# A change to a kernel

A Trainium2 kernel in raw Bass. Each change is traced through the code before it is run; then its result is given, and at the end why.

## The inputs

From the reference program:

~~~python
D_MODEL = 1024
BATCH = 1
SEQ = 512
DEPTH = 1
D_MIX = D_MODEL
D_LRU = D_MIX // 2
D_CONV = D_MIX - D_LRU
LRU_HEADS = 8
LRU_HEAD_DIM = D_LRU // LRU_HEADS
LRU_CONV_WIDTH = 4
LRU_C = 8.0
LRU_A_MIN = 0.9
LRU_A_MAX = 0.999
CONV_GROUPS = 8
CONV_GROUP_DIM = D_CONV // CONV_GROUPS
CONF_KERNEL = 31
PEER_HEADS = 8
PEER_N_KEYS = 128
PEER_N_EXPERTS = PEER_N_KEYS ** 2
PEER_D_QUERY = 256
PEER_HALF = PEER_D_QUERY // 2
PEER_TOPK = 16
PEER_BLOCK = 128
EPS = 1e-6
DEPTH_2 = 2
N_A_LAYERS = (DEPTH_2 + 1) // 2
N_B_LAYERS = DEPTH_2 - N_A_LAYERS
HEAD_DIM = 64
N_HEADS = D_MODEL // HEAD_DIM
N_KV = 4
GQA_R = N_HEADS // N_KV
KV_DIM = N_KV * HEAD_DIM
NUM_BUCKETS = 32
MAX_DISTANCE = 2048
CMP_BLOCK = 32
CMP_STRIDE = 16
CMP_HIDDEN = 256
SEL_BLOCK = 64
SEL_TOPN = 8
SEL_Q_CHUNK = 16
FORCE_BONUS = 100.0
WIN = 256
BAND_BLOCK = 128
DILATIONS = ((128, 1), (512, 4), (2048, 16))
N_DIL = len(DILATIONS)
FFN_HIDDEN = -(-8 * D_MODEL // (3 * 256)) * 256
RMS_EPS = 1e-6
def setup_inputs(seed=0):
    out = dict(first_inputs(seed))
    for name, value in second_inputs(seed + 1).items():
        if name != "x":
            out[name + "_2"] = value
    return out
def setup_inputs(seed=0):
    import zlib
    import numpy as np
    out = dict(_drawn_inputs(seed))
    spreads = {}
    factors = {'lru_b_rg': 6.112,
     'lru_b_ig': 5.395,
     'beta_lru': 2.999,
     'beta_conv': 2.772,
     'a_b_gate_2': 3.275,
     'a_pe_k_2': 8.0,
     'kv_norm_2': 4.103}
    for name, (base, spread) in spreads.items():
        noise = np.random.default_rng([zlib.crc32(name.encode()), seed]).standard_normal(out[name].shape)
        drawn = base * np.exp(spread * noise) if base else spread * noise
        out[name] = __import__('jax').numpy.asarray(drawn.astype(out[name].dtype))
    for name, factor in factors.items():
        out[name] = (out[name] * factor).astype(out[name].dtype)
    return out
~~~

## The kernel

This version passes the check below. Parts that the changes do not touch are left out, as marked.

~~~python
from contextlib import ExitStack
import numpy as np
import concourse.bass as bass
from concourse import mybir
P = 128
ALU = mybir.AluOpType
ACT = mybir.ActivationFunctionType
F32 = mybir.dt.float32
F32R = mybir.dt.float32r
I32 = mybir.dt.int32
U32 = mybir.dt.uint32
AX_X = mybir.AxisListType.X
T = 512
TT = T // P
D = 1024
# ... lines 16 to 20 left out
PH, NKEY, TOPK = 8, 128, 16
SLOTS = PH * TOPK
HP = 2 * PH
NH, DH, NKV = 16, 64, 4
# ... lines 25 to 27 left out
NCMP = (T - 32) // 16 + 1
# ... lines 29 to 55 left out
RING = 4
# ... lines 57 to 66 left out
PAIR = 2
GROUPS = TOPK // PAIR
ROWRING = 4
NROWCHUNK = -(-ROWLEN // 512)
NCONST = 5 * P + TOPK + 1
NORMS = (("mix", DK), ("conv", LK), ("lru", LK), ("ffn", DK), ("fin1", DK), ("a_mix", DK), ("a_ffn", DK),
# ... lines 73 to 79 left out
class Steps:
    def __init__(self, eng, sem):
        self.eng, self.sem, self.base, self.k = eng, sem, 0, 0
    def do(self, ins):
        ins.then_inc(self.sem, 1)
        self.k += 1
    def settle(self, apart=None):
        self.eng.wait_ge(self.sem, self.base + self.k)
        if apart:
            apart(self.eng)
    def loop(self, start, end, per):
        return StepLoop(self, start, end, per)
class StepLoop:
    def __init__(self, steps, start, end, per):
        self.s, self.start, self.end, self.per = steps, start, end, per
    def __enter__(self):
        self.before = self.s.base, self.s.k
# ... lines 97 to 104 left out
def program(nc, t):
    with ExitStack() as ctx:
        def sb(name, shape, dtype=F32):
            return ctx.enter_context(nc.sbuf_tensor(name, shape, dtype))
        def sem(name):
            return ctx.enter_context(nc.semaphore(name))
        ps = ctx.enter_context(nc.psum_tensor("ps", [P, 8, 512], F32))
# ... lines 112 to 127 left out
        ident = consts[:, 0:P]
# ... lines 129 to 131 left out
        iota16 = consts[:, 4 * P:4 * P + TOPK]
        eps = consts[:, 4 * P + TOPK:4 * P + TOPK + 1]
        flip = consts[:, 4 * P + TOPK + 1:]
        class Region:
            def __init__(self, at=0):
                self.at = at
            def take(self, *shape):
                size = int(np.prod(shape))
                ap = arena[:, self.at:self.at + size]
                self.at += size
                assert self.at <= ARENA, self.at
                names = "abcd"[:len(shape)]
                if len(shape) > 1:
                    ap = ap.rearrange(f"p ({' '.join(names)}) -> p {' '.join(names)}",
                                      **dict(zip(names[:-1], shape[:-1])))
                return ap
        def col(name, k=0):
            return vec[:, VEC[name] + k:VEC[name] + k + 1]
        def bank(b):
            return ps[:, b, :]
# ... lines 152 to 158 left out
        gw = m.take(4 * LK, P)
        rgate = m.take(2, LK, T)
        igate = m.take(2, LK, T)
        tanh_la = m.take(2, LK, T)
        wrk = m.take(2, LK, T)
        lamw = m.take(6, 2 * LK)
        onehot = tanh_la.rearrange("p a b c -> p (a b c)")[:, 0:ROWLEN]
        rowbuf = wrk.rearrange("p a b c -> p (a b c)")[:, 0:ROWLEN]
# ... lines 167 to 181 stand in the diff
        topv, topi, topif = e.take(2, TOPK), e.take(2, TOPK).bitcast(U32), e.take(2, TOPK)
        bestv, pos = e.take(TOPK), e.take(TOPK).bitcast(U32)
        posab, posf = e.take(2, TOPK).bitcast(U32), e.take(2, TOPK)
# ... lines 185 to 192 stand in the diff
        hg = a.take(2, 2, 2, 2 * NCMP)
        kcmp = a.take(2, NCMP)
        vcmp = a.take(256)
        gateA = a.take(TT, 3 * NH)
        w2 = a.take(2, 2, DH)
        pe2 = a.take(2, CMP_POS)
        wg = a.take(DK, 3 * NH)
        after = a.at
# ... lines 201 to 221 left out
        x_in, vec_in, const_in, gw_in, onehot_in, rel_in = (sem(x) for x in (
            "x_in", "vec_in", "const_in", "gw_in", "onehot_in", "rel_in"))
        w_landed = [sem(f"w_landed{j}") for j in range(RING)]
        unit_done = sem("unit_done")
        tile_drained = sem("tile_drained")
        split_hi, split_lo = sem("split_hi"), sem("split_lo")
        n_split_hi, n_split_lo = sem("n_split_hi"), sem("n_split_lo")
        gated_ready, hid_hi_ready, hid_ready = sem("gated_ready"), sem("hid_hi_ready"), sem("hid_ready")
        sq_ready, ms_ready, std_ready, n_ready = sem("sq_ready"), sem("ms_ready"), sem("std_ready"), sem("n_ready")
        dve_step, act_step = sem("dve_step"), sem("act_step")
        rel_neg, row_ready, row_copied, rows_stored = sem("rel_neg"), sem("row_ready"), sem("row_copied"), sem("rows_stored")
        gw_zero, pads, gb_in = sem("gw_zero"), sem("pads"), sem("gb_in")
        sigb_ready, glu_ready, xpad_ready, gelug_ready, xc_ready = (sem(x) for x in (
            "sigb_ready", "glu_ready", "xpad_ready", "gelug_ready", "xc_ready"))
        gates_ready, gates_read, a_ready, w_ready, root_ready = (sem(x) for x in (
            "gates_ready", "gates_read", "a_ready", "w_ready", "root_ready"))
        lam_in, lam_e, lam_u, lam_ln, lam_c = (sem(x) for x in ("lam_in", "lam_e", "lam_u", "lam_ln", "lam_c"))
        ylru_ready, conv_ready, mean_ready, cen_ready, censq_ready, var_ready, cstd_ready, cn_ready, yconv_ready = (
            sem(x) for x in ("ylru_ready", "conv_ready", "mean_ready", "cen_ready", "censq_ready", "var_ready",
                             "cstd_ready", "cn_ready", "yconv_ready"))
        out_done = sem("out_done")
# ... lines 243 to 258 left out
        def norm_root(act, name):
            act.wait_ge(ms_ready, norm_index[name] + 1)
            act.activation(std[:, :], bank(4), ACT.Sqrt, bias=eps).then_inc(std_ready, 1)
        def norm_mean(pe, name, ones):
            for k in range(dict(NORMS)[name]):
                pe.wait_ge(sq_ready, squared[name] + k + 1)
                mm = pe.matmul(bank(4), ones, sq[:, k, :], start=k == 0, stop=k == dict(NORMS)[name] - 1)
            mm.then_inc(ms_ready, 1)
# ... lines 267 to 269 left out
        def norm_scale(dve, step, name, src, gain, dst, again=False, split=False):
# ... lines 271 to 274 left out
            for k in range(len(src)):
                dve.scalar_tensor_tensor(out=dst[k], in0=src[k], scalar=col(gain, k), in1=rstd[:, :],
                                         op0=ALU.mult, op1=ALU.mult).then_inc(n_ready, 1)
# ... lines 278 to 284 left out
        def stream(pe, name, rhs, after=None):
# ... lines 286 to 288 left out
            def body(i, first=False):
                for j in range(RING):
# ... lines 291 to 296 left out
                    for k in range(kt):
                        mm = pe.matmul(bank(j // 2 if two else j), ring[:, j, k * P:(k + 1) * P],
                                       rhs[k + kt * (j % 2) if two else k],
                                       start=k == 0 and not (two and j % 2), stop=k == kt - 1 and not (two and not j % 2))
                    mm.then_inc(unit_done, 1)
# ... lines 302 to 322 left out
        def act_stage(act, name, norm, *drains):
            _, units, kt = next(s for s in STREAM if s[0] == name)
            u0, rounds = FIRST_UNIT[name], units // RING
            def hi(i, no):
                j = no % RING
                act.wait_ge(w_landed[j], 16 * (u0 // RING + 1 + i + no // RING))
                act.wait_ge(unit_done, u0 + RING * i + no - 1)
                act.copy(w_hi[:, j % 2, 0:kt * P], ring[:, j, 0:kt * P]).then_inc(split_hi, 1)
            def body(i, drain, last=False):
# ... lines 332 to 341 left out
            for (start, drain), end in zip(drains, ends):
                with act.Fori(start, end) as i:
                    body(i, drain)
            body(rounds - 1, drain, last=True)
# ... lines 346 to 349 left out
        def stream_split(pe, name, hi, lo):
            _, units, kt = next(s for s in STREAM if s[0] == name)
            o0, c0, two = FIRST_TILE[name], split_units[name], kt == 11
            with pe.Fori(0, units // RING) as i:
                for j in range(RING):
# ... lines 355 to 359 left out
                    for k in range(kt):
                        x, cols = k + kt * (j % 2) if two else k, slice(k * P, (k + 1) * P)
                        for part, (w, r) in enumerate(((w_hi, hi), (w_hi, lo), (w_lo, hi))):
                            mm = pe.matmul(bank(j // 2 if two else j), w[:, j % 2, cols], r[:, x, :],
                                           start=k == 0 and part == 0 and not (two and j % 2),
                                           stop=k == kt - 1 and part == 2 and not (two and not j % 2))
                    mm.then_inc(unit_done, 1)
        def unit_full(eng, name, i, j):
            eng.wait_ge(unit_done, FIRST_UNIT[name] + RING * i + j + 1)
        def add_residual(dve, name):
            kt = next(s for s in STREAM if s[0] == name)[2]
            per, tiles = (2, 2) if kt == 11 else (1, RING)
            with dve.Fori(0, DK // tiles) as i:
                for j in range(tiles):
                    unit_full(dve, name, i, per * j + per - 1)
                    tile = h[:, bass.ds(tiles * i + j, 1), :].rearrange("p a t -> p (a t)")
                    dve.tensor_tensor(tile, bank(j), tile, ALU.add).then_inc(tile_drained, 1)
        def residual_ready(eng, name):
            return lambda k: eng.wait_ge(tile_drained, FIRST_TILE[name] + k + 1)
        def group_std(c):
            return sq[:, LK + c, :]
# ... lines 381 to 390 stand in the diff
        def landings(tt, i, g):
            return 16 * PAIR * ((tt * ROUNDS + i) * (GROUPS // ROWRING) + g // ROWRING + 1)
        def peer_pe(pe):
            norm_mean(pe, "ffn", ones_d)
            pe.wait_ge(n_ready, norm_tiles["ffn"] + DK)
            for q in range(2 * TT):
                if q >= 2:
                    pe.wait_ge(tok_copied, q - 1)
                for j in range(4):
                    tr = pe.transpose(ps[:, 5 + q % 2, P * j:P * j + P], n[:, 4 * (q % 2) + j, P * (q // 2):P * (q // 2) + P],
                                      ident)
                tr.then_inc(tok_turned, 1)
            pe.wait_ge(sk_in, 16)
            pe.wait_ge(tok_copied, 2 * TT)
            def scores(i):
                pe.wait_ge(tile_drained, FIRST_TILE["w_q"] + RING * (i + 1))
                for tt in range(TT):
                    if i:
                        pe.wait_ge(scores_drained, TT * (i - 1) + tt + 1)
                    for j in range(4):
                        mm = pe.matmul(ps[:, 4 + tt, P * j:P * j + P], qT[:, 4 * i + j, P * tt:P * tt + P],
                                       skT[:, 4 * i + j, :], start=True, stop=True)
# ... lines 413 to 425 stand in the diff
            norm_squares(act, "ffn", hs, residual_ready(act, "w_out"))
            norm_root(act, "ffn")
            def exps(i):
                act.wait_ge(ex_ready, i + 1)
                act.activation(ex, ex, ACT.Exp).then_inc(ex_done, 1)
            with act.Fori(0, HP // RING) as i:
                for j in range(RING):
                    unit_full(act, "w_q", i, j)
                    act.copy(qT[:, bass.ds(RING * i + j, 1), :], bank(j)).then_inc(tile_drained, 1)
                for tt in range(TT):
                    act.wait_ge(scores_full, TT * i + tt + 1)
                    act.copy(s_all[:, tt, bass.ds(512 * i, 512)], bank(4 + tt)).then_inc(scores_drained, 1)
                for x in range(2):
                    exps(2 * i + x)
            def gelu(w, g):
                act.wait_ge(dots_ready, GROUPS * w + g + 1)
# ... lines 442 to 451 stand in the diff
            norm_squares(act, "fin1", hs, lambda k: act.wait_ge(peer_added, 2 * TT))
            norm_root(act, "fin1")
        def retrieve(dve, step, tt, i):
            step.do(dve.tensor_copy(scur.rearrange("p a b -> p (a b)"),
                                    s_all[:, bass.ds(tt, 1), bass.ds(2 * NKEY * i, 2 * NKEY)].rearrange("p a b -> p (a b)")))
            step.settle(apart)
            for p in range(2):
                step.do(dve.max(topv[:, p, 0:8], scur[:, p, :]))
# ... lines 460 to 470 left out
            step.do(dve.tensor_tensor(cand, spread(topv[:, 0, :], TOPK),
                                      topv[:, 1, :].unsqueeze(1).broadcast_to([P, TOPK, TOPK]), ALU.add))
# ... lines 473 to 492 left out
            step.do(dve.tensor_tensor(hot, spread(posf, TOPK),
                                      iota16.unsqueeze(1).unsqueeze(1).broadcast_to([P, 2, TOPK, TOPK]), ALU.is_equal))
            step.settle()
            step.do(dve.tensor_tensor(hot, hot, topif.unsqueeze(2).broadcast_to([P, 2, TOPK, TOPK]), ALU.mult))
            step.settle()
            step.do(dve.tensor_reduce(pick, hot, AX_X, ALU.add))
            step.settle()
            dve.scalar_tensor_tensor(out=expert_id[:, bass.ds(tt, 1), bass.ds(TOPK * i, TOPK)].rearrange("p a b -> p (a b)"),
                                     in0=pick[:, 0, :], scalar=float(NKEY), in1=pick[:, 1, :],
                                     op0=ALU.mult, op1=ALU.add).then_inc(ids_ready, 1)
            yield
        RETRIEVE_STEPS = 24
        def gates(dve, step, tt, i):
            dve.wait_ge(ex_done, tt * ROUNDS + i + 1)
            step.do(dve.tensor_reduce(sm[:, 0:1], ex, AX_X, ALU.add))
            step.settle()
            step.do(dve.reciprocal(sm[:, 1:2], sm[:, 0:1]))
            step.settle()
            step.do(dve.tensor_scalar(gate[:, bass.ds(tt, 1), bass.ds(TOPK * i, TOPK)].rearrange("p a b -> p (a b)"),
                                      ex, sm[:, 1:2], None, ALU.mult))
            step.settle(apart)
# ... lines 514 to 546 stand in the diff
                    for _ in retrieve(dve, step, 0, 2 * i + x):
                        pass
                    gates(dve, step, 0, 2 * i + x)
# ... lines 550 to 607 stand in the diff
            with pool.Fori(1, ROUNDS) as i:
                pool.wait_ge(ids_ready, i + 1)
                round_(0, i)
            with pool.Fori(1, TT) as tt:
                with pool.Fori(0, ROUNDS) as i:
                    pool.wait_ge(ids_ready, ROUNDS * tt + ROUNDS)
                    round_(tt, i)
        silu_ready = {x: sem(f"silu_ready_{x}") for x in "ab"}
# ... lines 616 to 623 left out
        def swiglu_act(act, l):
# ... lines 625 to 628 left out
            def silus(i, j):
                if j % 2 == 0:
                    unit_full(act, f"{l}_up", i, j)
                    act.wait_ge(tile_drained, o0 + 4 * i + j - 2)
                    act.activation(silu[:, j // 2, :], bank(j), ACT.Silu).then_inc(silu_ready[l], 1)
            act_stage(act, f"{l}_up", f"{l}_ffn", (0, silus))
            act_stage(act, f"{l}_down", None, (0, None))
        def swiglu_dve(dve, step, l):
            x = "ab".index(l)
            norm_scale(dve, step, f"{l}_ffn", hs, f"{l}_ffn_g", ns, split=True)
            with dve.Fori(0, FK // 2) as i:
                for pr in range(2):
                    no = 2 * i + pr + 1
                    dve.wait_ge(silu_ready[l], no)
                    unit_full(dve, f"{l}_up", i, 2 * pr + 1)
                    dve.tensor_tensor(gated[:, pr, :], silu[:, pr, :], bank(2 * pr + 1), ALU.mult).then_inc(tile_drained, 2)
                    hi, lo = (y[:, bass.ds(2 * i + pr, 1), :].rearrange("p a t -> p (a t)") for y in (hid_hi, hid_lo))
                    dve.wait_ge(tile_drained, FIRST_TILE[f"{l}_up"] + 4 * i + 2 * pr + 2)
                    dve.tensor_copy(hi, gated[:, pr, :]).then_inc(hid_hi_ready, 1)
                    dve.wait_ge(hid_hi_ready, FK * x + no)
# ... lines 649 to 656 left out
        LA.p, LA.pt, LA.tab, LA.q, LA.sm, LA.banks = pA, ptA, tabA, qcurA, smA, 2
        LB.p, LB.pt, LB.tab, LB.q, LB.sm, LB.banks = pB, ptB, tabB, qcurB, smB, 3
        LA.name, LB.name = "a", "b"
        for L in (LA, LB):
            (L.scores_ready, L.bank_read, L.max_ready, L.exp_done, L.probs_ready, L.turned, L.pt_copied, L.pv_done,
             L.q_staged, L.o_drained) = (sem(f"{x}_{L.name}") for x in (
                 "scores_ready", "bank_read", "max_ready", "exp_done", "probs_ready", "turned", "pt_copied", "pv_done",
                 "q_staged", "o_drained"))
            L.tab_in = [sem(f"tab_in_{L.name}{x}") for x in range(2)]
            L.tab_dmas = 3
        def branches(L, gp, half, qt):
            g, lo = 2 * gp + half, 64 * half
            rows = slice(lo, lo + 64)
# ... lines 670 to 701 left out
        STEPS = 2 * TT
# ... lines 703 to 714 left out
        def attn_pe(pe, L, tiles):
# ... lines 716 to 728 left out
            def turn(it, s, gp, nxt):
# ... lines 730 to 732 left out
                for c in range(chunks(L, qt)):
                    no = chunk_no(L, s) + c
                    if no >= 2:
                        pe.wait_ge(L.pt_copied, it * per_pair + no - 1)
                    for x, (at, width, _) in enumerate(bl[4 * c:4 * c + 4]):
                        tr = pe.transpose(ps[0:width, 4 + no % 2, P * x:P * x + P], L.p[:, s % 2, at:at + width], ident)
                    tr.then_inc(L.turned, 1)
            def values(it, s, gp, nxt):
# ... lines 741 to 745 left out
                for x, (_, width, v) in enumerate(bl):
                    mm = pe.matmul(ps[64 * half:64 * half + 64, 6, P * qt:P * qt + P], v,
                                   L.pt[0:width, s % 2, P * x:P * x + P], start=x == 0, stop=x == len(bl) - 1)
                mm.then_inc(L.pv_done, 1)
# ... lines 750 to 765 left out
        def attn_dve(dve, step, L):
            nb = len(branches(L, 0, 0, 0))
            A = L is LA
            per_pair = chunk_no(L, STEPS)
            def row_max(it, s, gp, nxt):
# ... lines 771 to 779 left out
                for x, (bk, c, width, _, _, tab, _) in enumerate(branches(L, g, half, qt)):
                    ins = dve.tensor_tensor_reduce(
# ... lines 782 to 786 left out
                    else:
                        ins.then_inc(L.bank_read, 1)
                dve.wait_ge(L.bank_read, it * (STEPS * L.banks) + L.banks * (s + 1))
                if A:
                    dve.tensor_scalar(L.sm[:, s % 2, 3:6], mx, -1.0, None, ALU.mult).then_inc(L.max_ready, 1)
# ... lines 792 to 794 left out
                dve.tensor_scalar(L.sm[:, s % 2, 3:4], L.sm[:, s % 2, 12:13], -1.0, None,
                                  ALU.mult).then_inc(L.max_ready, 1)
            def normalise(it, s, gp, nxt):
# ... lines 798 to 818 left out
                for x, b_ in enumerate(br):
                    pr = L.p[:, s % 2, at:at + b_[2]]
                    ins = dve.tensor_scalar(pr, pr, inv[:, x:x + 1], None, ALU.mult)
# ... lines 822 to 824 left out
                ins.then_inc(L.probs_ready, 1)
# ... lines 826 to 834 left out
            per = STEPS * (7 if A else 3)
# ... lines 836 to 839 left out
        def attn_act(act, L):
            A = L is LA
            per_pair = chunk_no(L, STEPS)
            def exponentials(it, s, gp, nxt):
# ... lines 844 to 846 left out
                for x, b_ in enumerate(branches(L, g, half, qt)):
                    pr = L.p[:, s % 2, at:at + b_[2]]
                    y = 3 + x if A else 3
                    ins = act.activation(pr, pr, ACT.Exp, bias=L.sm[:, s % 2, y:y + 1],
                                         accum_out=L.sm[:, s % 2, 6 + x:7 + x])
                    at += b_[2]
                ins.then_inc(L.exp_done, 1)
            def copy_turned(it, s, gp, nxt):
# ... lines 855 to 858 left out
                for c in range(chunks(L, qt)):
                    no = chunk_no(L, s) + c
                    act.wait_ge(L.turned, it * per_pair + no + 1)
# ... lines 862 to 864 left out
                    if full:
                        ins = act.copy(dst[:, 0:P * full], src[:, 0:P * full])
                    if full < len(part):
                        w = part[-1][1]
                        ins = act.copy(dst[0:w, P * full:P * full + P], src[0:w, P * full:P * full + P])
                    ins.then_inc(L.pt_copied, 1)
            def drain(it, half):
                rows = slice(64 * half, 64 * half + 64)
                act.wait_ge(L.pv_done, it * STEPS + TT * (half + 1))
                act.copy(attn[rows, bass.ds(it, 1), :].rearrange("p o (a t) -> p (o a) t", a=TT),
                         bank(6)[rows].rearrange("p (a t) -> p a t", a=TT)[:, :, ::-1]).then_inc(L.o_drained, 1)
# ... lines 876 to 889 left out
        def attn_pool(pool, L, src, tiles):
            nb = len(branches(L, 0, 0, 0))
            def stage(it, half):
                rows = slice(64 * half, 64 * half + 64)
# ... lines 894 to 899 left out
            pool.tensor_tensor(mark, held[:, 1:2], held[:, 1:2], ALU.add).then_inc(L.q_staged, 1)
# ... lines 901 to 923 left out
        wg_in, w1_in, w2_in, pe_in, tcmp_in = (sem(x) for x in ("wg_in", "w1_in", "w2_in", "pe_in", "tcmp_in"))
        gl_ready, gl_biased, gate_ready, vt_turned, vt_copied, cin_ready, hc_ready, hg_ready, cmp_ready, cmp_copied = (
            sem(x) for x in ("gl_ready", "gl_biased", "gate_ready", "vt_turned", "vt_copied", "cin_ready", "hc_ready",
                             "hg_ready", "cmp_ready", "cmp_copied"))
        vt_turned_b, vt_copied_b, gate_flipped = sem("vt_turned_b"), sem("vt_copied_b"), sem("gate_flipped")
        def turn_values(pe, src, first, groups, turned, copied):
            for q in range(2 * groups):
# ... lines 931 to 933 left out
                for j in range(4):
                    tt, gp = 2 * tp + j // 2, j % 2
                    tr = pe.transpose(ps[:, 6 + q % 2, P * j:P * j + P], src[:, first[x] + gp, P * tt:P * tt + P], ident)
# ... lines 937 to 947 left out
        def layer_a_pe(pe):
# ... lines 949 to 951 left out
            for tt in range(TT):
                for k in range(DK):
                    mm = pe.matmul(ps[:, 5, 48 * tt:48 * tt + 48], n[:, k, P * tt:P * tt + P], wg[:, k, :],
# ... lines 955 to 961 left out
            for kv in range(2):
                pe.wait_ge(cin_ready, kv + 1)
                for tile in range(2):
                    for p in range(CMP_POS // 2):
                        mm = pe.matmul(ps[:, 2 * kv + tile, 0:NKV * NCMP], w1[:, kv, p, P * tile:P * tile + P],
# ... lines 967 to 975 left out
            for g in range(NKV):
                u, half = divmod(g, 2)
                for tile in range(2):
                    mm = pe.matmul(ps[0:NCMP, 5, 64 * g:64 * g + 64], hg[:, 1, tile, half, NCMP * u:NCMP * u + NCMP],
# ... lines 980 to 1005 left out
        def layer_a_dve(dve, step):
# ... lines 1007 to 1012 left out
            for kv in range(2):
                for g in range(NKV):
                    rows = slice(64 * (g % 2), 64 * (g % 2) + 64)
                    for ab in range(2):
                        ins = dve.tensor_tensor(
# ... lines 1018 to 1084 left out
        def _(sp):
# ... lines 1086 to 1089 left out
            for name, units, kt in STREAM:
# ... lines 1091 to 1095 left out
                def load(i, j, first):
                    if not first:
                        sp.wait_ge(unit_done, u0 + RING * i + j - RING + 1)
                    sp.dma_start(ring[:, j, 0:kt * P],
                                 t[name][bass.ds(RING * i + j, 1)].rearrange("u p c -> p (u c)")).then_inc(w_landed[j], 16)
# ... lines 1101 to 1110 left out
        def _(pe):
# ... lines 1112 to 1133 left out
            for c in range(LK):
# ... lines 1135 to 1137 left out
                pe.matmul(bank(4 + c), ones_g, cacc[:, c, :], start=True, stop=True).then_inc(mean_ready, 1)
            for c in range(LK):
                pe.wait_ge(cen_ready, c + 1)
                pe.wait_ge(censq_ready, c + 1)
                pe.matmul(bank(4 + c), ones_g, sq[:, c, :], start=True, stop=True).then_inc(var_ready, 1)
# ... lines 1143 to 1154 left out
        def _(act):
# ... lines 1156 to 1159 left out
            for c in range(NROWCHUNK):
                act.wait_ge(row_ready, c + 1)
                w = min(512, ROWLEN - 512 * c)
                act.copy(rowbuf[0:NH, 512 * c:512 * c + w], ps[0:NH, 5 + c % 2, 0:w]).then_inc(row_copied, 1)
# ... lines 1164 to 1170 left out
            for c in range(LK):
                act.wait_ge(unit_done, 2 * c + 2)
                act.activation(sigb[:, c, :], bank((2 * c + 1) % 4), ACT.Sigmoid).then_inc(sigb_ready, 1)
            act.wait_ge(pads, 1)
            for c in range(LK):
                act.wait_ge(unit_done, 8 + c + 1)
                act.wait_ge(tile_drained, 8 + c)
                act.copy(xpad[:, c, 2:2 + T], bank(c)).then_inc(tile_drained, 1)
            act.wait_ge(vec_in, 16)
            for c in range(LK):
                act.wait_ge(unit_done, 12 + c + 1)
                act.wait_ge(tile_drained, 12 + c)
                act.activation(gelug[:, c, :], bank(c), ACT.Gelu_apprx_tanh).then_inc(tile_drained, 1)
# ... lines 1184 to 1211 left out
            for c in range(LK):
                act.wait_ge(var_ready, c + 1)
                act.activation(group_std(c), bank(4 + c), ACT.Sqrt, bias=eps).then_inc(cstd_ready, 1)
# ... lines 1215 to 1232 left out
        def _(dve):
# ... lines 1234 to 1245 left out
            dve.scalar_tensor_tensor(out=lamw[:, 0, :], in0=lam, scalar=-1.0, in1=lam, op0=ALU.mult, op1=ALU.max).then_inc(lam_in, 1)
            norm_scale(dve, step, "mix", hs, "mix_g", ns)
            dve.wait_ge(lam_e, 1)
            dve.tensor_scalar(lamw[:, 2, :], lamw[:, 1, :], 1.0, None, ALU.add).then_inc(lam_u, 1)
# ... lines 1250 to 1264 left out
            dve.scalar_tensor_tensor(out=lamw[:, 5, :], in0=lamw[:, 3, :], scalar=-8.0, in1=lamw[:, 0, :],
                                     op0=ALU.mult, op1=ALU.add).then_inc(lam_c, 1)
            for pair in range(2):
                for c in (2 * pair, 2 * pair + 1):
                    dve.wait_ge(sigb_ready, c + 1)
                    dve.tensor_tensor(gpad[:, c, CONF_TAPS // 2:CONF_TAPS // 2 + T], bank((2 * c) % 4), sigb[:, c, :],
                                      ALU.mult).then_inc(tile_drained, 2)
# ... lines 1272 to 1275 left out
                with step.loop(1, CONF_TAPS, 2) as tap:
                    for c in (2 * pair, 2 * pair + 1):
                        step.eng.wait_ge(step.sem, step.base - 1 + c % 2)
# ... lines 1279 to 1290 left out
            for tap in range(1, LRU_TAPS):
                for c in range(LK):
                    dve.wait_ge(dve_step, step.base + before + LK * (tap - 1) + c + 1)
                    ins = dve.scalar_tensor_tensor(out=xc[:, c, :], in0=xpad[:, c, tap:tap + T],
# ... lines 1295 to 1298 left out
                    else:
                        ins.then_inc(xc_ready, 1)
            for c in range(LK):
                dve.wait_ge(mean_ready, c + 1)
                dve.tensor_tensor(cacc[:, c, :], cacc[:, c, :], bank(4 + c), ALU.subtract).then_inc(cen_ready, 1)
            for d in range(2):
# ... lines 1305 to 1311 left out
                dve.scalar_tensor_tensor(out=wrk[:, d], in0=tanh_la[:, d], scalar=-2.0, in1=wrk[:, d],
                                         op0=ALU.mult, op1=ALU.mult).then_inc(w_ready, 1)
# ... lines 1314 to 1324 left out
            dve.tensor_tensor(gelug, gelug, tanh_la[:, 0], ALU.mult).then_inc(ylru_ready, 1)
            for c in range(LK):
# ... lines 1327 to 1329 left out
                dve.tensor_tensor(cacc[:, c, :], cacc[:, c, :], sigb[:, c, :], ALU.mult).then_inc(cn_ready, 1)
# ... lines 1331 to 1369 left out
def bias_onehot():
    out = np.zeros((NBUCKET + 1, ROWLEN), np.float32)
    def put(at, d, ok):
        d, ok = np.asarray(d), np.asarray(ok)
        cols = at + np.arange(len(d))
        out[t5_bucket(np.maximum(d, 0))[ok], cols[ok]] = 1.0
        out[NBUCKET, cols[~ok]] = 1.0
    for name, (top, size, allowed) in ROWS.items():
        d = top - np.arange(size)
        put(ROW_AT[name], d, allowed(d))
    for b in range(16):
        d = (15 - b) - 31 + 16 * (31 - np.arange(CMP_LEN))
        put(ROW_AT["cmp"] + b * CMP_LEN, d, d >= 0)
    return out
def constants():
    c = np.zeros((P, NCONST), np.float32)
    c[:, 0:P] = np.eye(P)
    c[:, P:2 * P] = 1.0 / D
    c[:, 2 * P:3 * P] = 1.0 / DL
    group = np.arange(P) // 64
    c[:, 3 * P:4 * P] = (group[:, None] == group[None, :]) / 64.0
    c[:, 4 * P:4 * P + TOPK] = np.arange(TOPK)
    c[:, 4 * P + TOPK] = EPS
    c[:, 4 * P + TOPK + 1:] = np.eye(P)[::-1]
    return c
def layout(i):
    g = {k: np.asarray(v) for k, v in i.items()}
# ... lines 1397 to 1400 left out
    gw = np.stack([g["lru_w_rg"][0], g["lru_w_ig"][0]], 1).reshape(2, 2, LK, 2, 64, 64)
# ... lines 1402 to 1405 left out
    def down(w):
        return np.ascontiguousarray(np.asarray(w).reshape(2, 11, P, DK, P).transpose(3, 0, 2, 1, 4)
                                    .reshape(2 * DK, P, 11 * P))
    qw = g["b_w_q_2"][0]
    bq = np.concatenate([paired(qw[:, d * D:(d + 1) * D], 1) for d in range(3)], 1)
    kvw = g["kv_w_2"].reshape(D, 3, 2, 256).transpose(0, 2, 1, 3).reshape(D, 1536)
    return {
        "x": np.ascontiguousarray(g["x"][0].reshape(T, DK, P).transpose(2, 1, 0)),
        "consts": constants(), "onehot": bias_onehot(), "rel_bias_2": g["rel_bias_2"],
        "vec": np.ascontiguousarray(np.concatenate([columns(v) for v in vec], 1)),
        "gw": np.ascontiguousarray(gw), "gate_bias": np.ascontiguousarray(g["a_b_gate_2"][0]),
        "w_in": units(g["w_in"][0], pairs + list(range(8))),
# ... lines 1418 to 1424 stand in the diff
        "w1": np.ascontiguousarray(np.stack([g["a_w1_k_2"][0], g["a_w1_v_2"][0]]).reshape(2, 2, CMP_POS // 2, DH, 256)
                                   .transpose(1, 3, 0, 2, 4).reshape(P, 2, CMP_POS // 2, 256)),
        "w2": np.ascontiguousarray(np.stack([g["a_w2_k_2"][0], g["a_w2_v_2"][0]]).reshape(2, 2, P, DH)
                                   .transpose(2, 0, 1, 3)),
        "a_out": units(paired(g["a_w_out_2"][0], 0)),
        "a_up": units(g["ffn_w_up_2"][0], up), "a_down": down(g["ffn_w_down_2"][0]),
        "kv": units(kvw), "b_q": units(bq), "b_out": units(paired(g["b_w_out_2"][0], 0)),
        "b_up": units(g["ffn_w_up_2"][1], up), "b_down": down(g["ffn_w_down_2"][1]),
    }
def kernel(**inputs):
# ... lines 1435 to 1445 left out
    return np.ascontiguousarray(out.transpose(2, 1, 0)).reshape(1, T, D)
~~~

## The check

Each version is built for the chip and then run in the instruction-level simulator with its race detector on. The run must end, and the outputs must be finite and agree with the reference within bounds. A version can fail by a data race, a semaphore race, a deadlock, NaN or inf, wrong values, a read of memory that it has not written, or a refusal by the build. The simulator fills memory that was never written with NaN and refuses most reads of bytes that still belong to an earlier tile.

## Change 1, to the kernel above

~~~diff
--- before.py
+++ after.py
@@ -167,15 +167,17 @@
         relb = m.take(NH)
         e = Region()
         qT = e.take(HP, T)
-        urow = qT.rearrange("p a b -> p (a b)").rearrange("p (s d) -> p s d", s=8)
+        uv_low = qT.rearrange("p a b -> p (a b)").rearrange("p (s d) -> p s d", s=4)
         skT = e.take(HP, NKEY)
         s_all = e.take(TT, HP * NKEY)
-        vrow_odd = e.take(4, D)
-        vrow_even = n[:, :, :].rearrange("p a b -> p (a b)").rearrange("p (s d) -> p s d", s=4)
-        vrow = [x[:, y:y + PAIR, :] for x in (vrow_even, vrow_odd) for y in (0, PAIR)]
+        uv_mid = e.take(2, 2 * D)
+        uv_high = n[:, :, :].rearrange("p a b -> p (a b)").rearrange("p (s d) -> p s d", s=2)
+        uvrow = [uv_low[:, 0:2, :], uv_low[:, 2:4, :], uv_mid, uv_high]
         ntok = sq[:, :, :].rearrange("p a b -> p (a b)").rearrange("p (s d) -> p s d", s=TT)
         ncur = e.take(D)
-        acc = e.take(2, D)
+        acc = e.take(D)
+        zeros = e.take(P)
+        diag = e.take(ROWRING, PAIR, P)
         scur, swork = e.take(2, NKEY), e.take(2, NKEY)
         cand, cwork = e.take(TOPK, TOPK), e.take(TOPK * TOPK)
         hot = e.take(2, TOPK, TOPK)
@@ -185,8 +187,8 @@
         pick, ex, sm = e.take(2, TOPK), e.take(TOPK), e.take(4)
         expert_id = e.take(TT, SLOTS).bitcast(I32)
         gate = e.take(TT, SLOTS)
-        idu, idv = e.take(ROWRING, PAIR).bitcast(I32), e.take(ROWRING, PAIR).bitcast(I32)
-        dots, gel, wslot = e.take(ROWRING, PAIR), e.take(ROWRING, PAIR), e.take(ROWRING, PAIR)
+        ids = e.take(ROWRING, PAIR).bitcast(I32)
+        dots, gel = e.take(ROWRING, PAIR), e.take(ROWRING, PAIR)
         a = Region()
         proj = a.take(20, T)
         vtok = a.take(2, TT, 256)
@@ -381,10 +383,10 @@
         tok_turned, tok_copied, ntok_ready, sk_in, scores_full, scores_drained = (sem(x) for x in (
             "tok_turned", "tok_copied", "ntok_ready", "sk_in", "scores_full", "scores_drained"))
         ex_ready, ex_done, ids_ready, id_copied = (sem(x) for x in ("ex_ready", "ex_done", "ids_ready", "id_copied"))
-        u_landed = [sem(f"u_landed{p}") for p in range(ROWRING)]
-        v_landed = [sem(f"v_landed{p}") for p in range(ROWRING)]
-        dots_ready, gel_ready, v_used = sem("dots_ready"), sem("gel_ready"), sem("v_used")
-        acc_ready, acc_turned, peer_added = sem("acc_ready"), sem("acc_turned"), sem("peer_added")
+        uv_landed = [sem(f"uv_landed{p}") for p in range(ROWRING)]
+        dots_ready, gel_ready, diag_ready, uv_used = (sem(x) for x in ("dots_ready", "gel_ready", "diag_ready", "uv_used"))
+        zeros_ready, acc_full, acc_ready = sem("zeros_ready"), sem("acc_full"), sem("acc_ready")
+        acc_turned, peer_added = sem("acc_turned"), sem("peer_added")
         ROUNDS = PH
         def group_no(tt, i, g):
             return (tt * ROUNDS + i) * GROUPS + g
@@ -413,13 +415,32 @@
                     mm.then_inc(scores_full, 1)
             stream(pe, "w_q", ns, after=scores)
             pe.wait_ge(scores_drained, 4 * TT)
+            def weighted_rows(tt, i):
+                for g in range(GROUPS):
+                    p = g % ROWRING
+                    pe.wait_ge(diag_ready, group_no(tt, i, g) + 1)
+                    for r in range(PAIR):
+                        for q in range(2):
+                            mm = pe.matmul(bank(q), diag[:, p, r, :], uvrow[p][:, r, D + 512 * q:D + 512 * q + 512],
+                                           start=False, stop=False)
+                    mm.then_inc(uv_used, 1)
+            pe.wait_ge(zeros_ready, 1)
             for tt in range(TT):
-                pe.wait_ge(acc_ready, tt + 1)
+                if tt:
+                    pe.wait_ge(acc_ready, 2 * tt)
                 for q in range(2):
+                    pe.matmul(bank(q), zeros, ntok[:, tt, 512 * q:512 * q + 512], start=True, stop=False)
+                with pe.Fori(0, ROUNDS) as i:
+                    weighted_rows(tt, i)
+                for q in range(2):
+                    pe.matmul(bank(q), zeros, ntok[:, tt, 512 * q:512 * q + 512], start=False,
+                              stop=True).then_inc(acc_full, 1)
+                for q in range(2):
+                    pe.wait_ge(acc_ready, 2 * tt + q + 1)
                     if tt:
                         pe.wait_ge(peer_added, 2 * (tt - 1) + q + 1)
                     for j in range(4):
-                        tr = pe.transpose(ps[:, 5 + q, P * j:P * j + P], acc[:, 0, P * (4 * q + j):P * (4 * q + j) + P], ident)
+                        tr = pe.transpose(ps[:, 5 + q, P * j:P * j + P], acc[:, P * (4 * q + j):P * (4 * q + j) + P], ident)
                     tr.then_inc(acc_turned, 1)
             norm_mean(pe, "fin1", ones_d)
         def peer_act(act):
@@ -442,10 +463,10 @@
                 act.activation(gel[:, g % ROWRING, :], dots[:, g % ROWRING, :],
                                ACT.Gelu_apprx_tanh).then_inc(gel_ready, 1)
             with act.Fori(0, (TT - 1) * ROUNDS) as w:
-                gelu(w, 0)
-                exps(w + ROUNDS)
-                for g in range(1, GROUPS):
+                for g in range(GROUPS):
                     gelu(w, g)
+                    if g == 1:
+                        exps(w + ROUNDS)
             with act.Fori((TT - 1) * ROUNDS, TT * ROUNDS) as w:
                 for g in range(GROUPS):
                     gelu(w, g)
@@ -514,33 +535,26 @@
         GATE_STEPS = 3
         def dot_products(dve, tt, i, g):
             p = g % ROWRING
-            dve.wait_ge(u_landed[p], landings(tt, i, g))
+            dve.wait_ge(uv_landed[p], landings(tt, i, g))
             for r in range(PAIR):
-                u = urow[:, PAIR * p + r, :]
+                u = uvrow[p][:, r, 0:D]
                 ins = dve.tensor_tensor_reduce(out=u, in0=u, in1=ncur, scale=1.0, scalar=0.0, op0=ALU.mult, op1=ALU.add,
                                                accum_out=dots[:, p, r:r + 1])
             ins.then_inc(dots_ready, 1)
-        def weighted_sum(dve, step, tt, i, g):
-            p, no = g % ROWRING, group_no(tt, i, g)
-            dve.wait_ge(gel_ready, no + 1)
-            step.do(dve.tensor_tensor(wslot[:, p, :], gel[:, p, :],
-                                      gate[:, bass.ds(tt, 1), bass.ds(TOPK * i + PAIR * g, PAIR)].rearrange("p a b -> p (a b)"),
-                                      ALU.mult))
-            step.settle()
-            dve.wait_ge(v_used, no + 1)
-            dve.wait_ge(v_landed[p], landings(tt, i, g))
+        def weights(dve, tt, i, g):
+            p = g % ROWRING
+            dve.wait_ge(gel_ready, group_no(tt, i, g) + 1)
             for r in range(PAIR):
-                ins = dve.scalar_tensor_tensor(out=acc[:, r, :], in0=vrow[p][:, r, :], scalar=wslot[:, p, r:r + 1],
-                                               in1=acc[:, r, :], op0=ALU.mult, op1=ALU.add)
-            ins.then_inc(v_used, 1)
-        SUM_STEPS = 1
+                ins = dve.tensor_scalar(diag[:, p, r, :], ident, gel[:, p, r:r + 1],
+                                        gate[:, bass.ds(tt, 1), bass.ds(TOPK * i + PAIR * g + r, 1)].rearrange("p a b -> p (a b)"),
+                                        ALU.mult, ALU.mult)
+            ins.then_inc(diag_ready, 1)
         def peer_dve(dve, step):
             norm_scale(dve, step, "ffn", hs, "ffn_g", ns)
             for q in range(2 * TT):
                 dve.wait_ge(tok_turned, q + 1)
                 dve.tensor_copy(ntok[:, q // 2, 512 * (q % 2):512 * (q % 2) + 512], bank(5 + q % 2)).then_inc(tok_copied, 1)
-            dve.wait_ge(scores_drained, 1)
-            dve.memset(sm, 0.0).then_inc(v_used, 1)
+            dve.memset(zeros, 0.0).then_inc(zeros_ready, 1)
             with step.loop(0, ROUNDS // 2, 2 * (RETRIEVE_STEPS + GATE_STEPS)) as i:
                 dve.wait_ge(scores_drained, TT * i + 1)
                 for x in range(2):
@@ -550,58 +564,51 @@
             dve.wait_ge(scores_drained, 4 * TT)
             def tile(tt, last):
                 step.do(dve.tensor_copy(ncur, ntok[:, bass.ds(tt, 1), :].rearrange("p a b -> p (a b)")))
-                step.do(dve.memset(acc, 0.0))
                 step.settle(apart)
-                per = GROUPS * SUM_STEPS + (0 if last else RETRIEVE_STEPS + GATE_STEPS)
+                per = 0 if last else RETRIEVE_STEPS + GATE_STEPS
                 with step.loop(0, ROUNDS, per) as i:
                     parts = [] if last else retrieve(dve, step, tt + 1, i)
                     for g in range(GROUPS):
                         dot_products(dve, tt, i, g)
-                        if g >= 2:
-                            weighted_sum(dve, step, tt, i, g - 2)
+                        if g >= 1:
+                            weights(dve, tt, i, g - 1)
                         if g < 4 and not last:
                             next(parts)
                         if g == 6 and not last:
                             gates(dve, step, tt + 1, i)
-                    weighted_sum(dve, step, tt, i, GROUPS - 2)
-                    weighted_sum(dve, step, tt, i, GROUPS - 1)
-                dve.wait_ge(v_used, group_no(tt, ROUNDS - 1, GROUPS - 1) + 2)
-                step.settle()
-                dve.tensor_tensor(acc[:, 0, :], acc[:, 0, :], acc[:, 1, :], ALU.add).then_inc(acc_ready, 1)
+                    weights(dve, tt, i, GROUPS - 1)
+                for q in range(2):
+                    dve.wait_ge(acc_full, 2 * tt + q + 1)
+                    dve.tensor_copy(acc[:, 512 * q:512 * q + 512], bank(q)).then_inc(acc_ready, 1)
                 for q in range(2):
                     dve.wait_ge(acc_turned, 2 * tt + q + 1)
                     part = h[:, 4 * q:4 * q + 4, bass.ds(P * tt, P)]
                     dve.tensor_tensor(part, ps[:, 5 + q, :].rearrange("p (a b) -> p a b", a=4), part,
                                       ALU.add).then_inc(peer_added, 1)
-                return 2 + ROUNDS * per
-            with step.loop(0, TT - 1, 2 + ROUNDS * (GROUPS * SUM_STEPS + RETRIEVE_STEPS + GATE_STEPS)) as tt:
+                return 1 + ROUNDS * per
+            with step.loop(0, TT - 1, 1 + ROUNDS * (RETRIEVE_STEPS + GATE_STEPS)) as tt:
                 tile(tt, False)
             tile(TT - 1, True)
             norm_scale(dve, step, "fin1", hs, "fin1_g", hs)
         def peer_pool(pool):
             pool.wait_ge(n_ready, norm_tiles["lru"] + LK)
             pool.dma_start(skT, t["sub_keys"]).then_inc(sk_in, 16)
-            def gather(tt, i, g, table, ids, rows, landed, used, least, copies):
-                p = g % ROWRING
-                if least is not None:
-                    pool.wait_ge(used, least)
+            def gather(tt, i, g, fresh):
+                p, no = g % ROWRING, group_no(tt, i, g)
+                if not fresh:
+                    pool.wait_ge(uv_used, no - ROWRING + 1)
                     pool.tensor_tensor(held[:, 4:5], held[:, 1:2], held[:, 1:2], ALU.add)
                 pool.tensor_copy(ids[:, p, :], expert_id[:, bass.ds(tt, 1), bass.ds(TOPK * i + PAIR * g, PAIR)]
                                  .rearrange("p a b -> p (a b)")).then_inc(id_copied, 1)
-                pool.wait_ge(id_copied, copies)
+                pool.wait_ge(id_copied, no + 1)
                 pool.tensor_tensor(held[:, 3:4], held[:, 1:2], held[:, 1:2], ALU.add)
                 for r in range(PAIR):
-                    pool.indirect_dma_start(rows[:, r, :], None, t[table],
+                    pool.indirect_dma_start(uvrow[p][:, r, :], None, t["peer_uv"],
                                             bass.IndirectOffsetOnAxis(ap=ids[:, p, r:r + 1], axis=0)
-                                            ).then_inc(landed[p], 16)
+                                            ).then_inc(uv_landed[p], 16)
             def round_(tt, i, first=False):
                 for g in range(GROUPS):
-                    p, no = g % ROWRING, group_no(tt, i, g)
-                    fresh = first and g < ROWRING
-                    gather(tt, i, g, "peer_u", idu, urow[:, PAIR * p:PAIR * p + PAIR, :], u_landed, dots_ready,
-                           None if fresh else no - ROWRING + 1, 2 * no + 1)
-                    gather(tt, i, g, "peer_v", idv, vrow[p], v_landed, v_used,
-                           None if fresh else no - ROWRING + 2, 2 * no + 2)
+                    gather(tt, i, g, first and g < ROWRING)
             pool.wait_ge(scores_drained, 4 * TT)
             pool.wait_ge(ids_ready, 1)
             round_(0, 0, True)
@@ -1418,7 +1425,7 @@
         "w_out": units(g["w_out"][0]),
         "w_q": units(g["peer_w_q"][0]),
         "sub_keys": np.ascontiguousarray(g["peer_sub_keys"][0].transpose(3, 0, 1, 2).reshape(P, HP, NKEY)),
-        "peer_u": g["peer_u"][0], "peer_v": g["peer_v"][0],
+        "peer_uv": np.ascontiguousarray(np.concatenate([g["peer_u"][0], g["peer_v"][0]], 1)),
         "a_in": units(np.concatenate([paired(a_in[:, :D], 1), a_in[:, D:D + 1536]], 1)),
         "a_gate": np.ascontiguousarray(a_in[:, D + 1536:].reshape(DK, P, 3 * NH).transpose(1, 0, 2)),
         "pe": np.ascontiguousarray(np.stack([np.tile(g["a_pe_k_2"][0].T, (2, 1)), np.tile(g["a_pe_v_2"][0].T, (2, 1))], 1)),
~~~

### Trace

1. Hunks in order.
   - Arena: `uv_low` (over `qT`), `uv_mid` and `uv_high` (over `n`) form four ring slots. `acc` halves; `zeros` and `diag` are new. `idu`/`idv` merge into `ids`, and `wslot` goes.
   - Semaphores: `uv_landed`, `diag_ready`, `uv_used`, `zeros_ready` and `acc_full` come in. `u_landed`, `v_landed` and `v_used` go. `acc_ready` now counts two per tile.
   - PE: `weighted_rows` accumulates in banks 0 and 1, then transposes `acc` into banks 5 and 6.
   - ACT: `exps` moves from after gelu 0 to after gelu 1.
   - DVE: `weights` builds `diag`; `weighted_sum` and its steps go; bank copies go into `acc`.
   - Pool: one gather per group.
   - Host: `peer_uv` is the concatenation of u and v.

2. Shapes.
   - `qT` holds 16*512 = 8192 floats, which is 4 rows of 2048, so slots 0 and 1 take two rows each.
   - `uv_mid` is 2 rows of 2048. `n` is 8*512 = 4096 floats, which is 2 rows of 2048.
   - A `peer_uv` row is 1024+1024 = 2048 floats. The u half is `0:D`, and the v half is read at `D + 512*q` for q = 0, 1. No index leaves its row.

3. Space.
   - `vrow_odd` and `uv_mid` are both 4096 floats. `acc` gives back 1024, `diag` takes 4*2*128 = 1024, `zeros` takes 128, and the small arrays give back 16.
   - Net growth is 112 floats, or 448 bytes. ARENA is in a left-out line, so the total cannot be checked against it.

4. Does the matrix product give the weighted sum?
   - The stationary operand is a diagonal with value ident*gel*gate, and `lhsT.T @ rhs` scales each token's row by its own value. That is the old `wslot` times v.
   - The zero matmul with `start=True` clears and writes the whole bank, since its output is 128 by 512. Every later one uses `start=False`.
   - The two open groups are in banks 0 and 1. By the Trainium skill's PSUM page, the clear touches only its own bank.
   - `ntok` is finite, so zero times it is zero. The value is right.

5. Operands.
   - `diag`, `zeros` and `acc` are arena float32. Arena against `n` already occurs in the `n` by `wg` matmul, so slot 3 has a compatible dtype.
   - `tensor_scalar` takes two [P,1] scalars, both float32; the Vector page on scalar operands requires equal dtypes.
   - The gate scalar has a register-held offset, a form not seen for a scalar in the printed code. The Trainium skill states no rule against it, so a small build risk remains.

6. Who protects `diag[:, p]` when group no rewrites the slot of no-4?
   - `weights` waits only on `gel_ready` >= no+1. The gelu waits `dots_ready` >= no+1, and the dots wait `uv_landed[p]`.
   - The gather for no was issued after `pool.wait_ge(uv_used, no - ROWRING + 1)`, which is no-3, meaning PE finished group no-4. For no = 4 this is 1, for no = 37 it is 34, for no = 255 it is 252.
   - The chain is closed through semaphores. `dots`, `gel` and `ids` slots are guarded by the same chain.

7. Can PE read v before it lands?
   - PE waits `diag_ready` >= no+1. That follows gelu, dots, and `uv_landed[p]` at 32*(2*(8tt+i)+g//4+1), both DMAs of 16 each.
   - For tt=0, i=0, g=4 the value is 64: two gathers of 32 into slot 0. The second gather starts only after the first was consumed, so no foreign increment fills the count.
   - The in-place u write by DVE and the v read by PE touch disjoint columns.

8. Pool ids. `id_copied` rises once per gather, and the wait is no+1: 1 at the first, 256 at the last. The old ids were consumed, because `uv_used` implies their DMAs landed.

9. Does the moved `exps` deadlock against `weights`?
   - DVE order is dot0, part0, dot1, w0, part1, dot2, w1, part2, dot3, w2, part3. ACT order is gelu0, gelu1, exps, gelu2.
   - w2 needs gelu2, hence `ex_ready`, hence an increment in parts 0 to 2. The increment is in a left-out line.
   - In the passing version at g = 3, `weighted_sum` of group 1 came before part3 and needed gelu1, which stood behind `exps`. So the increment already lay in parts 0 to 2.
   - w1 needs only gelu1, now before `exps`. `gates` at g = 6 waits `ex_done`, by then reachable. The cycle does not form.

10. Ring liveness. Dot4 needs gather 4, which needs `uv_used` 1, hence w0, issued at g = 1. At the round's end w7 is issued before the next round. The pool's tile 1 waits `ids_ready` >= 16, reached during tile 0's rounds.

11. Step counts.
    - Non-last body: 24+3 = 27 steps. `tile` adds 1, so outer per is 1+8*27 = 217, matching the return.
    - The last tile's inner loop has per 0 and calls neither do nor settle. The enter and exit lines are left out, but zero matches the body.
    - Does `retrieve` need the removed settles of `weighted_sum`? The prologue runs `for _ in retrieve(...)` with nothing between parts, so it stands alone.

12. Banks 0 and 1 at the borders.
    - Before the first clear PE waited all `tile_drained` of `w_q` inside `scores` and `scores_drained` >= 16, so ACT has left them.
    - Per tile, PE increments `acc_full` to 2tt+1 and 2tt+2, and DVE copies each bank after its own count. PE may finish bank 1 while DVE reads bank 0: different banks.
    - Before the next clear PE waits `acc_ready` >= 2tt. At the end PE waited 8, so the following stream may write them.

13. Buffers at the tile end.
    - `acc` is rewritten after DVE waited both `acc_turned` of the previous tile. Banks 5 and 6 are guarded by `peer_added` 2(tt-1)+q+1.
    - `ncur` is rewritten after `acc_full`, which follows all dots through ACT and PE.

14. Removed waits and memset.
    - `sm` lost its memset. `gates` writes columns 0 and 1 before reading them.
    - `zeros` is written without the `scores_drained` wait, at floats 24576 to 24703 of the arena. DVE has by then waited `tok_turned` 8, which follows the whole `w_out` stage on PE and the ffn norm on ACT. Early mix users of those bytes are past.
    - Any left-out wait on `acc_ready` would see new counts; none is printed.

15. Slots over `qT` and `n`. Pool waits `scores_drained` >= 16 before the first gather. The scores read `qT` and the stream read `n` before that. The reuse is ordered.

16. Weighing. No certain fault appears. The riskiest new access is the rewrite of `diag[:, p]` while PE may read it, closed by `pool.wait_ge(uv_used, no - ROWRING + 1)`. The residue is the register-offset scalar, 448 bytes of arena and left-out lines. The forecast is a pass.

Verdict before the run: it passes the check (chance of passing: 80 in 100).

### Result

The version passed the check. It also gave the right result on a Trainium2 chip.

## Why change 1 passed

A near version deadlocked:

~~~text
DeadlockException: Deadlock detected!
simulate(): machine quiescent with 25 timeline(s) still parked — deadlock:
  Core 0: DVE waits for ACT, ACT waits for DVE.
  The program has branches, so an instruction said to be still to come may never run.
  Core 0: DVE is stuck at I-11499 (FusedRegOps, just before kernel.py:548): gel_ready (Sem172) is 1 and must be >= 2. ACT I-5200 (Activation, kernel.py:463) adds 1 on each pass of its loop, and ACT is stuck in that loop at I-5204; 15 more instructions would add to it
~~~

From that version to this one:

~~~diff
--- before.py
+++ after.py
@@ -464,8 +464,8 @@
                                ACT.Gelu_apprx_tanh).then_inc(gel_ready, 1)
             with act.Fori(0, (TT - 1) * ROUNDS) as w:
-                gelu(w, 0)
-                exps(w + ROUNDS)
-                for g in range(1, GROUPS):
+                for g in range(GROUPS):
                     gelu(w, g)
+                    if g == 1:
+                        exps(w + ROUNDS)
             with act.Fori((TT - 1) * ROUNDS, TT * ROUNDS) as w:
                 for g in range(GROUPS):
~~~

The easiest place to break is the three-way order of `exps`, the gelus and DVE's `weights`. DVE now calls `weights(dve, tt, i, g - 1)` before `next(parts)`. At g = 2 it therefore waits for gelu 1 after only two parts of `retrieve` have been issued. ACT runs in order, and `exps` waits for `ex_ready`, whose increment is in a left-out line. `if g == 1:` places `exps` behind gelu 1. The next gelu DVE needs is gelu 2, at g = 3, after part 2.

The near version kept `gelu(w, 0)`, `exps(w + ROUNDS)`, then the rest. Its message gives `gel_ready` as 1 and the need as 2: DVE was at group 1's `weights` in the first round. ACT was stuck in its loop, likely at the `ex_ready` wait. Part 2 came after DVE's blocked wait, so neither engine could move.

Together with the starting kernel, which needed gelu 1 only at g = 3, this places the increment in part 2, the third `next(parts)`. The deciding rule comes from the code and the message: an in-order engine must not put a wait ahead of the work that its awaited producer needs first.

The ring is kept safe by `pool.wait_ge(uv_used, no - ROWRING + 1)`; removing it is not run.

The trace in hindsight. The forecast was right. Step 9 decided it: it wrote out both engine orders, bounded the `ex_ready` increment to parts 0 to 2 from the starting kernel, and showed that gelu 1 now precedes `exps`. The near run narrows that to part 2.

Recounted: 448 bytes of growth, landing count 64, last `id_copied` wait 256, 27 and 217 steps, `zeros` at 24576 to 24703.

The result settles step 5's build doubt about the scalar with a register offset, and step 3's unknown ARENA limit. Steps 3, 9, 11 and 14 rested partly on left-out lines; step 14's earlier users of the `zeros` bytes are not all printed. Step 16 named the `diag` rewrite as riskiest; its chain holds, but the near run shows the tight place was step 9.

To carry over. When a change makes one engine consume another's result a group earlier, write both issue orders for one loop trip and check that no wait ahead of that result on the producer's queue needs work the consumer issues only after its own new wait.
